# A change to a kernel

A Trainium2 kernel in raw Bass. Each change is traced through the code before it is run; then its result is given, and at the end why.

## The inputs

From the reference program:

~~~python
D_MODEL = 2048
BATCH = 1
SEQ = 256
DEPTH = 2
DEC_BATCH = 8
DEC_SEQ = 1
PAST_LEN = 256
PAGE_SIZE = 128
HS = 64
D_A = D_MODEL // 2
H_A = D_A // HS
R_W = 64
R_A = 64
R_V = 32
GN_EPS = 64e-5
HD = 64
D_B = D_MODEL // 2
H_B = D_B // HD
G_KV = 4
R_Q = H_B // G_KV
KV_W = G_KV * HD
CMP_LEN = 32
CMP_STRIDE = 16
CMP_HID = 128
SEL_LEN = 64
N_TOP = 16
WIN = 512
Q_BLOCK = 32
NUM_BUCKETS = 32
MAX_DIST = 128
SCALE = HD ** -0.5
A_COLS = 4 * D_A + R_W + R_A
B_COLS = 2 * D_B + 6 * KV_W + 3 * H_B
IN_COLS = A_COLS + B_COLS + 2 * D_MODEL
ALPHA = (2 * DEPTH) ** 0.25
BETA = (8 * DEPTH) ** -0.25
LN_EPS = 1e-5
NEG = -1e30
kernel_name = 'hybrid_rwkv7_nsa_decoder_step'
~~~

The reference program's inputs, by name, type and shape:

~~~text
x_prompt: float32 [1, 256, 2048]
x_sample: float32 [8, 1, 2048]
cache_kv: float32 [2, 20, 128, 4, 4, 64]
cache_win_kv: float32 [2, 8, 256, 2, 4, 64]
state_wkv: float32 [2, 8, 16, 64, 64]
state_shift: float32 [2, 8, 4224]
page_table: int32 [8, 2]
w_in: float32 [2, 2048, 11952]
mu_shift: float32 [2, 4224]
rw_w0: float32 [2, 1024]
rw_w2: float32 [2, 64, 1024]
rw_a0: float32 [2, 1024]
rw_a2: float32 [2, 64, 1024]
rw_kk: float32 [2, 1024]
rw_ka: float32 [2, 1024]
rw_rk: float32 [2, 16, 64]
rw_gn_g: float32 [2, 1024]
rw_gn_b: float32 [2, 1024]
rw_v0: float32 [1, 1024]
rw_v1: float32 [1, 1024, 32]
rw_v2: float32 [1, 32, 1024]
cmp_w1: float32 [2, 2, 2048, 128]
cmp_b1: float32 [2, 2, 128]
cmp_w2: float32 [2, 2, 128, 64]
cmp_b2: float32 [2, 2, 64]
rel_bias: float32 [32, 16]
w_up_a: float32 [2, 1024, 2048]
w_up_b: float32 [2, 1024, 2048]
w_out: float32 [2, 2048, 2048]
ln_g: float32 [2, 2048]
ln_b: float32 [2, 2048]
~~~

## The kernel

This version passes the check below. Parts that the changes do not touch are left out, as marked.

~~~python
import math
from contextlib import ExitStack
import numpy as np
import concourse.bass as bass
from concourse import mybir
F32 = mybir.dt.float32
I32 = mybir.dt.int32
ALU = mybir.AluOpType
ACT = mybir.ActivationFunctionType
AX = mybir.AxisListType
P = 128
D = 2048
KT = D // P
SEQ, NB = 256, 8
T = SEQ + NB
DEPTH = 2
HD = 64
NG, NH = 4, 16
R0, K0, V0, LO, Z0 = 0, 8, 16, 24, 25
Q0, KV0, GL, ZB0 = 33, 41, 53, 54
A_TILES = 33
H_TILES = 62
C = 64
NCH = SEQ // C
NPAIR = 8
LEVELS = 5
NBLK = 15
NSQ = NB + 1
KEYS = SEQ + 1
A_COLS = 4224
GL_COL = 6784
TAIL_COL = GL_COL + 48
NEG = -1e30
ALPHA = (2 * DEPTH) ** 0.25
LN_EPS, GN_EPS = 1e-5, 64e-5
DECAY = -math.exp(-0.5)
SCALE = HD ** -0.5
MU, PW0, PA0, PKK, PKA, PRK, PGG, PGB, PV0 = 0, 33, 41, 49, 57, 65, 73, 81, 89
LNG, LNB, CB1, B2K = 97, 113, 129, 131
N_PAR = 132
OM, W0H, A0H, V0H, KA1 = 0, 33, 41, 49, 57
N_DER = 65
IDENT, ONES, BLOCK, STRICT, INCL, LV0 = 0, 1, 2, 3, 4, 5
N_MATS = 11
SEL_W = 98 + P
SELT_C = N_MATS * P + SEQ + 2 + SEL_W
MASK_C = SELT_C + 2 * P
N_CONST = MASK_C + NB * NB
TILES = ([("lo", LO)] + [("v", V0 + i) for i in range(8)] + [("k", K0 + i) for i in range(8)] + [("r", R0 + i) for i in range(8)]
         + [("z", Z0 + i) for i in range(8)] + [("kv", KV0 + i) for i in range(12)] + [("gl", GL)] + [("q", Q0 + i) for i in range(8)]
         + [("zb", ZB0 + i) for i in range(8)] + [("ga", i) for i in range(16)] + [("gb", i) for i in range(16)]
         + [("up", i) for i in range(16)] + [("out", i) for i in range(16)])
N_TILES = len(TILES)
FIRST = {}
for number, (kind, _) in enumerate(TILES):
    FIRST.setdefault(kind, number)
BEHIND = {"low": 12, "bon": 6, "a1": 4, "tok": 10, "x2": 3}
# ... lines 58 to 61 left out
def plan():
    upto = {}
    for L in range(DEPTH):
        first = L * N_TILES * KT
        m = upto[L, "start"] = first + (FIRST["r"] + 1) * KT
        m = upto[L, "ss"] = m + 10
        m = upto[L, "bc"] = m + 10
        for hp in range(NPAIR):
            m = upto[L, hp, "need"] = max(m, first + (FIRST["r"] + hp + 1) * KT)
            for name, n in BEHIND.items():
                m = upto[L, hp, name] = min(m + n, first + FIRST["ga"] * KT)
        upto[L, "mixers"] = first + FIRST["ga"] * KT
        upto[L, "gates"] = first + FIRST["up"] * KT
        upto[L, "up"] = first + FIRST["out"] * KT
        upto[L, "out"] = first + N_TILES * KT
    return upto
UPTO = plan()
def bucket(d):
    if d < 16:
        return max(d, 0)
    return min(31, 16 + int(math.log(d / 16) / math.log(8) * 16 + 1e-9))
def constants():
# ... lines 84 to 91 left out
    scan = np.tile((np.arange(SEQ) % C != 0)[None], (P, 1))
# ... lines 93 to 95 left out
    mask = np.tile(np.eye(NB).reshape(1, NB * NB), (P, 1))
    parts = mats + [scan, rows, sel, selt, mask]
    return np.concatenate([np.asarray(m, np.float32) for m in parts], 1)
class Steps:
    def __init__(self, sem, rounds):
        self.sem, self.value, self.passed, self.names = sem, {}, [0], []
        for it, names in enumerate(rounds):
            for name in names.split():
                self.names.append((it, name))
                self.value[it, name] = len(self.names)
            self.passed.append(len(self.names))
        self.k = 0
    def done(self, ins, it, name):
        assert self.names[self.k] == (it, name), ((it, name), self.names[self.k])
        self.k += 1
        ins.then_inc(self.sem, 1)
def hybrid_trunk(nc, ins, outs):
    (x_t, w_all, par, sht, lora, v2w, v1, b2v, toep, bs, states, c_cmp, c_sel, c_win, w1d, w2d, page_table, c_mats, pick) = ins
    (y_t, kv_t, win_old, wkv_prompt, shift_t, wkv_sample) = outs
    n_phys = c_cmp.shape[1]
    with ExitStack() as ctx:
        def sb(name, shape, dt=F32):
            return ctx.enter_context(nc.sbuf_tensor(name, shape, dt))
        def sem(name):
            return ctx.enter_context(nc.semaphore(name))
        XT = sb("XT", [P, KT, T])
        H = sb("H", [P, H_TILES, T])
        WT = sb("WT", [P, 2, KT, P])
        CM = sb("CM", [P, N_CONST])
        PICK = sb("PICK", [48, 48])
        TOEP = sb("TOEP", [P, NH, 2 * P])
        BS = sb("BS", [NH, KEYS + NBLK])
        PT = sb("PT", [P, DEPTH, N_PAR])
        PD = sb("PD", [P, DEPTH, N_DER])
        SHT = sb("SHT", [P, DEPTH, A_TILES, NB])
        SHO = sb("SHO", [P, A_TILES, NB + 1])
        VF = sb("VF", [P, 8, T])
        VT = sb("VT", [P, 3, 4 * P])
        GT = sb("GT", [P, 2, 48])
        GS = sb("GS", [NH, 3, NB])
        KCT = sb("KCT", [P, 2, NSQ * NBLK])
        KNVC = sb("KNVC", [P, NSQ * 4 * HD])
        KN = KNVC[:, 0:8 * T].rearrange("p (t n) -> p t n", n=T)
        VC = KNVC[0:NBLK, :].rearrange("p (s n) -> p s n", n=4 * HD)
# ... lines 140 to 143 left out
        PAGES = sb("PAGES", [1, 2 * NB], I32)
        ARENA_N = 11860
        ARENA = sb("ARENA", [P, ARENA_N])
        used = [0]
        def fresh():
            used[0] = 0
        def take(rows, *shape):
            n = int(np.prod(shape))
            a = ARENA[0:rows, used[0]:used[0] + n]
            used[0] += n
            assert used[0] <= ARENA_N, used
            if len(shape) == 2:
                a = a.rearrange("p (a b) -> p a b", b=shape[1])
            if len(shape) == 3:
                a = a.rearrange("p (a b c) -> p a b c", b=shape[1], c=shape[2])
            return a
        PB = ctx.enter_context(nc.psum_tensor("PB", [P, 8, 512], F32))
        def cm(i, n=1):
            return CM[:, i * P:(i + n) * P]
        SCAN = CM[:, N_MATS * P:N_MATS * P + SEQ]
        ROWOK = CM[:, N_MATS * P + SEQ:N_MATS * P + SEQ + 1]
        ident = cm(IDENT)
        def to_row(k):
            at = SELT_C - SEL_W + 98 - (32 * (k % 4) + 2 * (k // 4))
            return CM[:, at:at + P]
        def from_row(k):
            j, v = k % 4, k // 4
            return slice(32 * j, 32 * j + 32), CM[32 * j:32 * j + 32, SELT_C + v * P:SELT_C + v * P + P]
        MASK = CM[0:NH, MASK_C:MASK_C + NB * NB].rearrange("p (b n) -> p b n", n=NB)
        fresh()
        TLO, VV1, SQ = take(P, T), take(32, T), take(P, 8, T)
        RN = take(P, T)
        used[0] -= 9 * T
        TH, XX = ARENA[:, used[0]:used[0] + 3 * T].rearrange("p (a b) -> p a b", b=T), take(P, 8, P)
        LW, AV, CS = take(P, T), take(P, 2, T), take(P, SEQ)
        GP, GI = take(P, NCH, C + 1), take(P, SEQ)
        TMP, BB, KP, RK, VS = (take(P, T) for _ in range(5))
        KF = RK
        AR = take(P, NCH, 2, C)
        BT, KTT, BC, KC = (take(P, SEQ) for _ in range(4))
        LT, RB, AK, RKK, YY = (take(P, 4, P) for _ in range(5))
        LM = take(P, 4, P)
        TOK = take(P, 3, 2, P)
        RS, US = take(P, 2, C), take(P, 2, C)
        ST = take(P, 2, P)
        SV = take(P, 6, C)
        fresh()
        S4, M4 = take(P, C, C), take(P, C, C)
        VEC, SA, YS, YS2 = take(P, 6, C), take(P, C), take(P, C), take(C, P)
        fresh()
        SQG, TZ, GNR = take(P, 8, T), take(P, 8, T), take(P, T)
        fresh()
        CTX = take(P, NSQ, NG, P)
        W1D, W2 = take(P, 16, P), take(P, HD)
        HX, HY, HT = take(P, 2, 270), take(P, 2, 270), take(P, 2, 270)
        SG = take(48, T)
        fresh()
        QS, KD, KCD, VG, VCG = take(P, 2, T), take(P, 2, SEQ), take(P, 16), take(P, 4, HD), take(NBLK, HD)
        SS, SC, NM, RSM, RR, CG = take(P, 2, 3 * P), take(P, 2, 16), take(P, 2, 3), take(P, 2, 3), take(P, 2, 3), take(P, 2, 3)
        PTS, PCT = take(P, 2, 3 * P), take(NBLK, SEQ)
        SVB, SVW = take(P, 4, 256), take(P, 4, 256)
        KTS, QALL, QBD = take(P, 4, 2, KEYS), take(P, 32, NB), take(P, 2, NH)
        SAS, SCS, VCB, KCB = take(NH, 2, KEYS), take(NH, 16), take(NBLK, 256), take(P, 2, NBLK)
        NMS, RSS, RRS, CGS = take(NH, 3), take(NH, 3), take(NH, 3), take(NH, 3)
        SNEW = take(NH, 2, NB)
        PTT, PNT, PCC, OALL = take(P, 64), take(NB, 32), take(NBLK, NH), take(P, 32, NB)
        fresh()
        LSQ, LST = take(P, KT, T), take(P, T)
        d_const, d_par, d_toep, d_lora, d_w1, d_page = (sem(n) for n in (
            "const_loaded", "params_loaded", "bias_loaded", "lora_loaded", "cmp_loaded", "pages_loaded"))
        d_state, d_pt = (sem(n) for n in ("states_loaded", "page_table_loaded"))
        d_x = [sem(f"x_loaded{q}") for q in range(4)]
        d_att = [sem("att_loaded0"), sem("att_loaded1")]
        st_shift, st_kv, st_wkv, st_swkv, st_win, st_y = (sem(n) for n in (
            "shift_stored", "kv_stored", "wkv_stored", "sample_wkv_stored", "window_copied", "y_stored"))
        w_in_slot = [[sem(f"weights_in_slot{s}{h}") for h in "ab"] for s in range(2)]
        tile_done = [sem("tile_done0"), sem("tile_done1")]
        tile_out = [sem("tile_out0"), sem("tile_out1")]
        scaled = sem("tile_scaled")
        S = {}
        def steps(phase, rounds, **engines):
            for e, names in engines.items():
                S[phase + "_" + e] = Steps(sem(phase + "_" + e), [names(i) if callable(names) else names for i in range(rounds)])
        lv = range(1, LEVELS + 1)
        ch = range(NCH)
        steps("par", 1, v="om half ka")
# ... lines 230 to 235 left out
        steps("mix", DEPTH, a="tanh v gates pick", t="v0 v1 v2 v3 gates pick", v="gate")
        steps("mixv", DEPTH, a="v0 v1 v2")
        steps("rs", DEPTH, t="vec y", v="vec m1 sa w m2 s1 m3 s2 m4 y y2 out")
        steps("gn", DEPTH, t="mu mu2 var bc bc2", v="yc yc2 eps rs yn yn2 aff bon sz out", a="sq sq2 sqrt tanh")
# ... lines 240 to 246 left out
        steps("zb", DEPTH, a="tanh", v="sz out")
        steps("up", DEPTH * 16, v="a b")
        steps("xa", DEPTH, a="scale")
        steps("ln", DEPTH, t="mu var", v="yc eps rs yn aff", a="sq sqrt")
        def on(eng, key, it, name):
            eng.wait_ge(S[key].sem, S[key].value[it, name])
        def before(eng, key, it):
            if S[key].passed[it]:
                eng.wait_ge(S[key].sem, S[key].passed[it])
        def mark(key, it, ins, name):
            S[key].done(ins, it, name)
        def projected(eng, L, kind, i=0):
            n = L * N_TILES + FIRST[kind] + i
            eng.wait_ge(tile_out[n % 2], n // 2 + 1)
        def all_projected(eng, L, kind, i):
            n = L * N_TILES + FIRST[kind] + i
            eng.wait_ge(tile_out[n % 2], n // 2 + 1)
            eng.wait_ge(tile_out[1 - n % 2], (n - 1) // 2 + 1)
        def a_tile(L, kind, t):
            return VF[:, t - V0, :] if kind == "v" and L == 0 else H[:, t, :]
        block = ctx.enter_context(nc.Block())
        @block.sync
        def _(sp):
            for q in range(4):
                sp.dma_start(XT[:, 4 * q:4 * q + 4, :], x_t[:, 4 * q:4 * q + 4, :]).then_inc(d_x[q], 16)
            for n in range(DEPTH * N_TILES):
                L, i = divmod(n, N_TILES)
                s, u = n % 2, n // 2
                if u:
                    sp.wait_ge(tile_done[s], u)
                for half in range(2):
                    sp.dma_start(WT[:, s, 8 * half:8 * half + 8, :], w_all[L, i, :, 8 * half:8 * half + 8, :]).then_inc(w_in_slot[s][half], 16)
        @block.gpsimd
        def _(po):
            def dma(out, in_, s):
                po.dma_start(out, in_).then_inc(s, 16)
# ... lines 283 to 292 left out
            dma(TOEP[:, :, :], toep, d_toep)
            po.wait_ge(d_pt, 16)
            for L in range(DEPTH):
                dma(win_old[L], c_win[L], st_win)
# ... lines 297 to 309 left out
                on(po, "rw_a", (L + 1) * NPAIR - 1, f"o{NCH - 1}")
                po.wait_ge(st_wkv, (L + 1) * NPAIR * 32)
                dma(S4[:, :, :], states[L], d_state)
                on(po, "rs_v", L, "s2")
                dma(wkv_sample[L], S4[:, :, :], st_swkv)
                on(po, "gn_v", L, "out")
                for kd in range(2):
                    ik = L * 2 + kd
                    if kd:
                        on(po, "cm_t", ik - 1, "out")
                    dma(W1D[:, :, :], w1d[L, kd], d_w1)
                    dma(W2[:, :], w2d[L, kd], d_w1)
# ... lines 322 to 325 left out
                on(po, "cm_v", L * 2 + 1, "out")
# ... lines 327 to 337 left out
            dma(y_t, XT[:, :, :], st_y)
            po.wait_ge(st_y, 16)
            po.wait_ge(st_shift, DEPTH * 16)
            po.wait_ge(st_kv, DEPTH * 16)
            po.wait_ge(st_win, DEPTH * 16)
            po.wait_ge(st_wkv, DEPTH * NPAIR * 32)
            po.wait_ge(st_swkv, DEPTH * 16)
        @block.tensor
        def _(pe):
            mm, tr = nc.tensor.matmul, nc.tensor.transpose
            at = [0]
            def transpose(out, in_):
                return tr(out, in_, ident[0:in_.shape[0], 0:in_.shape[0]])
            def project(*place):
                while at[0] < UPTO[place]:
                    n, k = divmod(at[0], KT)
                    L, i = divmod(n, N_TILES)
                    kind, t = TILES[i]
                    s, u = n % 2, n // 2
                    if k == 0:
                        pe.wait_ge(w_in_slot[s][0], 16 * (u + 1))
                        if u:
                            pe.wait_ge(tile_out[s], u)
                        if kind == "lo" and L:
                            on(pe, "ln_v", L - 1, "aff")
                        if kind == "out" and t < 2:
                            all_projected(pe, L, "up", 15)
                    if n == 0 and k % 4 == 0:
                        pe.wait_ge(d_x[k // 4], 16)
                    if k == 8:
                        pe.wait_ge(w_in_slot[s][1], 16 * (u + 1))
                    m, bank, start, stop = P, 6 + s, k == 0, k == KT - 1
                    if kind == "up":
                        x = H[:, (Z0 if k < 8 else ZB0 - 8) + k, :]
                        bank, start, stop = (6 if k < 8 else 4) + s, k % 8 == 0, k % 8 == 7
                    elif kind == "out":
                        x = H[:, k, :]
                    else:
                        x = XT[:, k, :]
                        m = 48 if kind == "gl" else P
                    ins = mm(PB[0:m, bank, 0:T], WT[:, s, k, 0:m], x, start=start, stop=stop)
                    if k == KT - 1:
                        ins.then_inc(tile_done[s], 1)
                    at[0] += 1
            for L in range(DEPTH):
# ... lines 383 to 409 left out
                    def wait(*pairs):
                        for key, name in pairs:
                            on(pe, key, it, name)
# ... lines 413 to 505 left out
                for n, t in enumerate((6, 7, 10, 11)):
# ... lines 507 to 513 left out
                on(pe, "mix_v", L, "gate")
# ... lines 515 to 520 left out
                for q in range(6):
                    ins = transpose(PB[0:C, q // 4, (q % 4) * P:(q % 4) * P + P], SV[:, q, :])
                mark("rs_t", L, ins, "vec")
                on(pe, "rs_v", L, "y2")
                on(pe, "mix_a", L, "v")
# ... lines 526 to 531 left out
                on(pe, "gn_v", L, "yc")
# ... lines 533 to 535 left out
                on(pe, "gn_a", L, "sq")
# ... lines 537 to 541 left out
                on(pe, "gn_v", L, "rs")
# ... lines 543 to 546 left out
                on(pe, "gn_v", L, "yn")
# ... lines 548 to 551 left out
                on(pe, "gn_v", L, "yn2")
                for kd in range(2):
                    ik = L * 2 + kd
                    on(pe, "cm_a", ik, "ctx")
                    pe.wait_ge(d_w1, (ik + 1) * 32)
                    pe.wait_ge(d_page, (ik + 1) * NB * 32)
                    for s in range(16):
                        for gp in range(2):
# ... lines 560 to 562 left out
                    on(pe, "cm_v", ik, "g")
                    hx = HX.rearrange("p a (s g n) -> p a s g n", g=2, n=NBLK)
# ... lines 565 to 574 left out
                for g2 in range(2):
                    it = L * 2 + g2
                    for e in range(2):
                        for j in range(4):
# ... lines 579 to 595 left out
                            on(pe, "ap_v", it, f"ps{e}{j}")
# ... lines 597 to 602 left out
                            on(pe, "ap_a", it, f"pt{e}{j}")
# ... lines 604 to 611 left out
                before(pe, "ap_v", L * 2 + 2)
                for b in range(NB):
# ... lines 614 to 625 left out
                    on(pe, "as_v", it, "ps")
# ... lines 627 to 632 left out
                    on(pe, "as_a", it, "pt")
# ... lines 634 to 643 left out
                on(pe, "zb_v", L, "out")
# ... lines 645 to 657 left out
        def _(sc):
            act = nc.scalar.activation
            at = [0]
            def copy(out, in_):
                return act(out, in_, ACT.Copy)
            def take_out(*place):
                while (at[0] + 1) * KT <= UPTO[place]:
                    n = at[0]
                    L, i = divmod(n, N_TILES)
                    kind, t = TILES[i]
                    s, u = n % 2, n // 2
                    at[0] += 1
                    if kind in ("up", "out"):
                        continue
                    sc.wait_ge(tile_done[s], u + 1)
                    psum = PB[:, 6 + s, 0:T]
                    if kind in ("lo", "v", "k", "r", "z"):
                        if kind == "lo" and L == 0:
                            on(sc, "par_v", 0, "om")
                        act(a_tile(L, kind, t), psum, ACT.Copy, scale=PD[:, L, OM + t:OM + t + 1]).then_inc(scaled, 1)
                    elif kind in ("kv", "q", "zb"):
                        copy(H[:, t, :], psum).then_inc(tile_out[s], 1)
                    elif kind == "gl":
                        copy(H[0:48, t, :], PB[0:48, 6 + s, 0:T]).then_inc(tile_out[s], 1)
                    else:
                        if kind == "gb" and t == 0:
                            sc.wait_ge(st_kv, 16 * (L + 1))
                        act(H[:, t if kind == "ga" else Q0 + t, :], psum, ACT.Tanh, scale=0.5).then_inc(tile_out[s], 1)
            for L in range(DEPTH):
# ... lines 687 to 701 left out
                    def wait(*pairs):
                        for key, name in pairs:
                            on(sc, key, it, name)
# ... lines 705 to 756 left out
                if L:
                    before(sc, "as_t", L * NB)
                for n in range(4):
# ... lines 760 to 762 left out
                    if n < 3:
                        mark("mixv_a", L, ins, f"v{n}")
                mark("mix_a", L, ins, "v")
# ... lines 766 to 769 left out
                sc.wait_ge(st_swkv, (L + 1) * 16)
# ... lines 771 to 774 left out
                on(sc, "gn_v", L, "eps")
                mark("gn_a", L, act(GNR[:, :], GNR[:, :], ACT.Sqrt), "sqrt")
                mark("gn_a", L, act(TZ[:, :, :], H[:, Z0:Z0 + 8, :], ACT.Tanh, scale=0.5), "tanh")
                on(sc, "gn_v", L, "out")
                for kd in range(2):
                    ik = L * 2 + kd
                    if kd:
                        on(sc, "cm_t", ik - 1, "out")
                    for g in range(NG):
                        tile = H[(g % 2) * HD:(g % 2) * HD + HD, KV0 + 2 * kd + g // 2, 0:SEQ].rearrange("p (n two) -> p two n", two=2)
                        for par in range(2):
                            ins = copy(CTX[par * HD:par * HD + HD, NB, g, :], tile[:, par, :])
                    mark("cm_a", ik, ins, "ctx")
                    on(sc, "cm_v", ik, "x4")
                    mark("cm_a", ik, act(HT[:, :, :], HY[:, :, :], ACT.Tanh, scale=0.7978845608028654), "th")
                for g2 in range(2):
                    it = L * 2 + g2
                    for e in range(2):
# ... lines 793 to 807 left out
                        for j in range(4):
# ... lines 809 to 816 left out
                            on(sc, "ap_t", it, f"pt{e}{j}")
                            mark("ap_a", it, copy(PTS[:, :, :], PB[:, 3:5, 0:3 * P]), f"pt{e}{j}")
                for b in range(NB):
# ... lines 820 to 826 left out
                    on(sc, "as_t", it, "pt")
# ... lines 828 to 830 left out
                on(sc, "as_v", (L + 1) * NB - 1, "o")
# ... lines 832 to 842 left out
        def _(ve):
            tt, ts, stt = nc.vector.tensor_tensor, nc.vector.tensor_scalar, nc.vector.scalar_tensor_tensor
            cp, red, recip = nc.vector.tensor_copy, nc.vector.tensor_reduce, nc.vector.reciprocal
            at, mixed = [0], [0]
            def spread(a, *shape):
                return a.broadcast_to(list(shape))
            def mix(*place):
                while (at[0] + 1) * KT <= UPTO[place]:
                    n = at[0]
# ... lines 852 to 869 left out
            for L in range(DEPTH):
                def own(key, name):
                    on(ve, key, L, name)
# ... lines 873 to 892 left out
                for hp in range(NPAIR):
                    it = L * NPAIR + hp
                    def wait(*names):
                        for n in names:
                            key, name = n if isinstance(n, tuple) else ("rw_v", n)
                            on(ve, key, it, name)
                    def v(name, ins):
                        mark("rw_v", it, ins, name)
                    def par(col):
                        return PT[:, L, col + hp:col + hp + 1]
# ... lines 903 to 946 left out
                    def masked(out, bank, x, m):
                        for q in range(2):
                            src = PB[:, bank + q, :].rearrange("p (a c x n) -> p x a c n", a=2, x=2, n=C)[:, x]
                            ins = tt(o4(out[:, 2 * q:2 * q + 2]), src, spread(m4(m), P, 2, 2, C), ALU.mult)
                        return ins
# ... lines 952 to 980 left out
                    if it:
                        ve.wait_ge(st_wkv, it * 32)
                    v("st", nc.vector.memset(ST[:, :, :], 0.0))
                    for c in ch:
# ... lines 985 to 1001 left out
                across = lambda q: spread(VEC[:, q:q + 1, :], P, C, C)
                down = lambda x: spread(x.unsqueeze(2), P, C, C)
                s4, m4_ = S4[:, :, :], M4[:, :, :]
                ve.wait_ge(d_state, (L + 1) * 16)
                own("rs_v", "vec")
                mark("rs_v", L, tt(m4_, s4, across(4), ALU.mult), "m1")
                own("rs_v", "m1")
                mark("rs_v", L, red(SA[:, :], m4_, AX.X, ALU.add), "sa")
                mark("rs_v", L, tt(s4, s4, across(1), ALU.mult), "w")
                own("rs_v", "w")
                mark("rs_v", L, tt(m4_, down(SA[:, :]), across(5), ALU.mult), "m2")
                own("rs_v", "m2")
                mark("rs_v", L, tt(s4, s4, m4_, ALU.subtract), "s1")
                own("rs_v", "s1")
                mark("rs_v", L, tt(m4_, down(VEC[:, 3, :]), across(2), ALU.mult), "m3")
                own("rs_v", "m3")
                mark("rs_v", L, tt(s4, s4, m4_, ALU.add), "s2")
                own("rs_v", "s2")
                mark("rs_v", L, tt(m4_, s4, across(0), ALU.mult), "m4")
                own("rs_v", "m4")
                mark("rs_v", L, red(YS[:, :], m4_, AX.X, ALU.add), "y")
                own("rs_v", "y")
# ... lines 1024 to 1055 left out
                    def wait2(*pairs):
                        for key, name in pairs:
                            on(ve, key, ik, name)
# ... lines 1059 to 1080 left out
                    def wait3(*pairs):
                        for key, name in pairs:
                            on(ve, key, it, name)
# ... lines 1084 to 1134 left out
                    def wait4(*pairs):
                        for key, name in pairs:
                            on(ve, key, it, name)
# ... lines 1138 to 1179 left out
                for i in range(16):
# ... lines 1181 to 1183 left out
                    ga, gb = H[:, i, :], H[:, Q0 + i, :]
                    ve.wait_ge(tile_done[s], u + 1)
                    if i == 0:
                        all_projected(ve, L, "gb", 15)
                    mark("up_v", it, stt(ga, ga, 1.0, PB[:, 6 + s, 0:T], ALU.add, ALU.mult), "a")
                    mark("up_v", it, stt(gb, gb, 1.0, PB[:, 4 + s, 0:T], ALU.add, ALU.mult), "b")
                    on(ve, "up_v", it, "b")
                    tt(ga, ga, gb, ALU.add).then_inc(tile_out[s], 1)
                own("xa_a", "scale")
                for i in range(16):
                    n = L * N_TILES + FIRST["out"] + i
                    s, u = n % 2, n // 2
                    x = XT[:, i, :]
                    ve.wait_ge(tile_done[s], u + 1)
                    stt(x, PB[:, 6 + s, 0:T], 0.5, x, ALU.mult, ALU.add).then_inc(tile_out[s], 1)
                own("ln_t", "mu")
                mark("ln_v", L, stt(XT[:, :, :], spread(PB[:, 0:1, 0:T], P, KT, T), -1.0 / D, XT[:, :, :], ALU.mult, ALU.add), "yc")
# ... lines 1201 to 1219 left out
    for n, (kind, t) in enumerate(TILES):
# ... lines 1221 to 1238 left out
    v0 = np.broadcast_to(i["rw_v0"], (DEPTH, 8 * P))
# ... lines 1240 to 1273 left out
    pick = np.zeros((48, 3, 16), f)
# ... lines 1275 to 1294 left out
OUTPUTS = [(P, KT, T), (DEPTH, P, 12, T), (DEPTH, NB, P, 4, 256), (DEPTH, NPAIR, P, C), (DEPTH, P, A_TILES, NB + 1),
           (DEPTH, P, C, C)]
def kernel(**inputs):
# ... lines 1298 to 1301 left out
    arrays, ins, outs = {}, [], []
    for name, a in packed({k: _np.asarray(v) for k, v in inputs.items()}).items():
        arrays[f"in_{name}"] = a
        ins.append(nc.dram_tensor(f"in_{name}", a.shape, mybir.dt.from_np(a.dtype), kind="ExternalInput").ap())
    for i, shape in enumerate(OUTPUTS):
        outs.append(nc.dram_tensor(f"out_{i}", shape, F32, kind="ExternalOutput").ap())
# ... lines 1308 to 1311 left out
~~~

## The check

Each version is built for the chip and then run in the instruction-level simulator with its race detector on. The run must end, and the outputs must be finite and agree with the reference within bounds. A version can fail by a data race, a semaphore race, a deadlock, NaN or inf, wrong values, a read of memory that it has not written, or a refusal by the build. The simulator fills memory that was never written with NaN and refuses most reads of bytes that still belong to an earlier tile.

## Change 1, to the kernel above

~~~diff
--- before.py
+++ after.py
@@ -48,17 +48,24 @@
 N_CONST = MASK_C + NB * NB
 TILES = ([("lo", LO)] + [("v", V0 + i) for i in range(8)] + [("k", K0 + i) for i in range(8)] + [("r", R0 + i) for i in range(8)]
          + [("z", Z0 + i) for i in range(8)] + [("kv", KV0 + i) for i in range(12)] + [("gl", GL)] + [("q", Q0 + i) for i in range(8)]
-         + [("zb", ZB0 + i) for i in range(8)] + [("ga", i) for i in range(16)] + [("gb", i) for i in range(16)]
+         + [("zb", ZB0 + i) for i in range(8)] + [("gb", i) for i in range(16)] + [("ga", i) for i in range(16)]
          + [("up", i) for i in range(16)] + [("out", i) for i in range(16)])
 N_TILES = len(TILES)
 FIRST = {}
 for number, (kind, _) in enumerate(TILES):
     FIRST.setdefault(kind, number)
+GB_AT = [*range(V0, V0 + 9), KV0 + 6, KV0 + 7, KV0 + 10, KV0 + 11, GL, KV0, KV0 + 1]
 BEHIND = {"low": 12, "bon": 6, "a1": 4, "tok": 10, "x2": 3}
 BEHIND.update({f"y{j}": 2 for j in range(1, LEVELS + 1)})
 BEHIND.update({f"z{j}": 4 for j in range(1, LEVELS + 1)})
 for chunk in range(NCH):
     BEHIND.update({f"r{chunk}": 2, f"u{chunk}": 2, f"s{chunk}": 3})
+BEHIND_MIX = {"v0": 5, "v1": 5, "v2": 5, "v3": 5, "vec": 110, "mu": 4, "mu2": 5, "sq": 0, "var": 16, "gbc": 5, "bc2": 26,
+              "h0": 12, "out0": 48, "h1": 12, "out1": 0}
+for head in range(NH):
+    BEHIND_MIX.update({f"sc{head}": 6, f"pt{head}": 3, f"o{head}": 2})
+for sample in range(NB):
+    BEHIND_MIX.update({f"sc_s{sample}": 4, f"pt_s{sample}": 2, f"o_s{sample}": 2})
 def plan():
     upto = {}
     for L in range(DEPTH):
@@ -69,8 +76,10 @@
         for hp in range(NPAIR):
             m = upto[L, hp, "need"] = max(m, first + (FIRST["r"] + hp + 1) * KT)
             for name, n in BEHIND.items():
-                m = upto[L, hp, name] = min(m + n, first + FIRST["ga"] * KT)
-        upto[L, "mixers"] = first + FIRST["ga"] * KT
+                m = upto[L, hp, name] = min(m + n, first + FIRST["gb"] * KT)
+        m = upto[L, "mixers"] = first + FIRST["gb"] * KT
+        for name, n in BEHIND_MIX.items():
+            m = upto[L, name] = min(m + n, first + FIRST["up"] * KT)
         upto[L, "gates"] = first + FIRST["up"] * KT
         upto[L, "up"] = first + FIRST["out"] * KT
         upto[L, "out"] = first + N_TILES * KT
@@ -188,15 +197,14 @@
         ST = take(P, 2, P)
         SV = take(P, 6, C)
         fresh()
-        S4, M4 = take(P, C, C), take(P, C, C)
+        S4, M4 = take(P, C, C), take(P, C // 2, C)
         VEC, SA, YS, YS2 = take(P, 6, C), take(P, C), take(P, C), take(C, P)
+        CTX = take(P, NSQ, NG, P)
+        W2, SG = take(P, HD), take(48, T)
         fresh()
-        SQG, TZ, GNR = take(P, 8, T), take(P, 8, T), take(P, T)
-        fresh()
-        CTX = take(P, NSQ, NG, P)
-        W1D, W2 = take(P, 16, P), take(P, HD)
+        TZ, W1D, SQG, GNR = take(P, 8, T), take(P, 16, P), take(P, 8, T), take(P, T)
+        used[0] -= 9 * T
         HX, HY, HT = take(P, 2, 270), take(P, 2, 270), take(P, 2, 270)
-        SG = take(48, T)
         fresh()
         QS, KD, KCD, VG, VCG = take(P, 2, T), take(P, 2, SEQ), take(P, 16), take(P, 4, HD), take(NBLK, HD)
         SS, SC, NM, RSM, RR, CG = take(P, 2, 3 * P), take(P, 2, 16), take(P, 2, 3), take(P, 2, 3), take(P, 2, 3), take(P, 2, 3)
@@ -211,7 +219,8 @@
         LSQ, LST = take(P, KT, T), take(P, T)
         d_const, d_par, d_toep, d_lora, d_w1, d_page = (sem(n) for n in (
             "const_loaded", "params_loaded", "bias_loaded", "lora_loaded", "cmp_loaded", "pages_loaded"))
-        d_state, d_pt = (sem(n) for n in ("states_loaded", "page_table_loaded"))
+        d_state = [sem("states_loaded0"), sem("states_loaded1")]
+        d_pt, d_w2 = sem("page_table_loaded"), sem("cmp_out_loaded")
         d_x = [sem(f"x_loaded{q}") for q in range(4)]
         d_att = [sem("att_loaded0"), sem("att_loaded1")]
         st_shift, st_kv, st_wkv, st_swkv, st_win, st_y = (sem(n) for n in (
@@ -233,10 +242,10 @@
               a="th exp sv tok x2 " + " ".join(f"y{j}" for j in lv) + " " + " ".join(f"r{c} u{c} o{c}" for c in ch),
               v=lambda it: ("lw one gate cum " + ("vd vg vm " if it >= NPAIR else "") + "kb kf kp rk at rt bt kt bc kc bon lt rb ak rkk x0 x1 lm1 "
                             + " ".join(f"lm{j + 1} z{j}" for j in range(1, LEVELS)) + f" z{LEVELS} st " + " ".join(f"s{c}" for c in ch)))
-        steps("mix", DEPTH, a="tanh v gates pick", t="v0 v1 v2 v3 gates pick", v="gate")
-        steps("mixv", DEPTH, a="v0 v1 v2")
-        steps("rs", DEPTH, t="vec y", v="vec m1 sa w m2 s1 m3 s2 m4 y y2 out")
-        steps("gn", DEPTH, t="mu mu2 var bc bc2", v="yc yc2 eps rs yn yn2 aff bon sz out", a="sq sq2 sqrt tanh")
+        steps("mix", DEPTH, a="tanh gates pick", t="v0 v1 v2 v3 gates pick", v="gate")
+        steps("mixv", DEPTH, a="v0 v1 v2 v3")
+        steps("rs", DEPTH, t="vec y", v="vec " + " ".join(f"m1{h} sa{h} w{h} m2{h} s1{h} m3{h} s2{h} m4{h} y{h}" for h in range(2)) + " y2 out")
+        steps("gn", DEPTH, t="mu mu2 var bc bc2", v="yc yc2 eps rs yn yn2 aff bon sz out", a="sq sq2 tanh sqrt")
         steps("cm", DEPTH * 2, a="ctx th", t="h out", v="x x2 x3 x4 g out")
         steps("ap", DEPTH * 2, a=" ".join(f"stg{e} " + " ".join(f"exp{e}{j} pt{e}{j}" for j in range(4)) for e in range(2)),
               t=" ".join(f"sc{e}{j} pt{e}{j} o{e}{j}" for e in range(2) for j in range(4)),
@@ -309,20 +318,28 @@
                 before(po, "rw_t", (L + 1) * NPAIR)
                 on(po, "rw_a", (L + 1) * NPAIR - 1, f"o{NCH - 1}")
                 po.wait_ge(st_wkv, (L + 1) * NPAIR * 32)
-                dma(S4[:, :, :], states[L], d_state)
-                on(po, "rs_v", L, "s2")
-                dma(wkv_sample[L], S4[:, :, :], st_swkv)
-                on(po, "gn_v", L, "out")
-                for kd in range(2):
-                    ik = L * 2 + kd
-                    if kd:
-                        on(po, "cm_t", ik - 1, "out")
-                    dma(W1D[:, :, :], w1d[L, kd], d_w1)
-                    dma(W2[:, :], w2d[L, kd], d_w1)
+                halves = [slice(h * C // 2, (h + 1) * C // 2) for h in range(2)]
+                for h, i in enumerate(halves):
+                    dma(S4[:, i, :], states[L, :, i, :], d_state[h])
+                def load_pages(kd):
                     for b in range(NB):
                         for pg in range(2):
                             page = po.value_load(PAGES[0:1, b * 2 + pg:b * 2 + pg + 1], min_val=0, max_val=n_phys - 1)
                             dma(CTX[:, b, :, pg * HD:pg * HD + HD], c_cmp[L, page, kd], d_page)
+                on(po, "rs_t", L, "vec")
+                dma(W2[:, :], w2d[L, 0], d_w2)
+                load_pages(0)
+                for h, i in enumerate(halves):
+                    on(po, "rs_v", L, f"s2{h}")
+                    dma(wkv_sample[L, :, i, :], S4[:, i, :], st_swkv)
+                on(po, "rs_v", L, "out")
+                po.wait_ge(st_swkv, (L + 1) * 32)
+                dma(W1D[:, :, :], w1d[L, 0], d_w1)
+                on(po, "cm_t", L * 2, "h")
+                dma(W1D[:, :, :], w1d[L, 1], d_w1)
+                load_pages(1)
+                on(po, "cm_t", L * 2, "out")
+                dma(W2[:, :], w2d[L, 1], d_w2)
                 on(po, "cm_v", L * 2 + 1, "out")
                 for b in range(NB):
                     it = L * NB + b
@@ -341,7 +358,7 @@
             po.wait_ge(st_kv, DEPTH * 16)
             po.wait_ge(st_win, DEPTH * 16)
             po.wait_ge(st_wkv, DEPTH * NPAIR * 32)
-            po.wait_ge(st_swkv, DEPTH * 16)
+            po.wait_ge(st_swkv, DEPTH * 32)
         @block.tensor
         def _(pe):
             mm, tr = nc.tensor.matmul, nc.tensor.transpose
@@ -503,6 +520,9 @@
                 project(L, "mixers")
                 on(pe, "rw_a", (L + 1) * NPAIR - 1, f"o{NCH - 1}")
                 on(pe, "rw_v", (L + 1) * NPAIR - 1, f"s{NCH - 1}")
+                for q in range(6):
+                    ins = transpose(PB[0:C, q // 4, (q % 4) * P:(q % 4) * P + P], SV[:, q, :])
+                mark("rs_t", L, ins, "vec")
                 for n, t in enumerate((6, 7, 10, 11)):
                     projected(pe, L, "kv", t)
                     if n:
@@ -511,6 +531,7 @@
                         transpose(PB[:, 2, q * P:q * P + P], H[:, KV0 + t, q * P:q * P + P])
                     ins = transpose(PB[0:NB, 2, SEQ:SEQ + P], H[:, KV0 + t, SEQ:T])
                     mark("mix_t", L, ins, f"v{n}")
+                    project(L, f"v{n}")
                 on(pe, "mix_v", L, "gate")
                 for t in range(2):
                     ins = transpose(PB[:, 4, t * 48:t * 48 + 48], SG[:, t * P:t * P + P])
@@ -518,49 +539,54 @@
                 for b in range(3):
                     ins = mm(PB[0:NH, 5, b * NB:b * NB + NB], PICK[:, b * NH:b * NH + NH], SG[:, SEQ:T], start=True, stop=True)
                 mark("mix_t", L, ins, "pick")
-                for q in range(6):
-                    ins = transpose(PB[0:C, q // 4, (q % 4) * P:(q % 4) * P + P], SV[:, q, :])
-                mark("rs_t", L, ins, "vec")
+                project(L, "vec")
                 on(pe, "rs_v", L, "y2")
-                on(pe, "mix_a", L, "v")
+                on(pe, "mixv_a", L, "v3")
                 mark("rs_t", L, transpose(PB[:, 2, 0:C], YS2[:, :]), "y")
                 on(pe, "mix_a", L, "pick")
                 on(pe, "rs_v", L, "out")
                 for k in range(6):
                     ins = mm(PB[:, k, 0:T], cm(BLOCK), H[:, R0 + k, :], start=True, stop=True)
                 mark("gn_t", L, ins, "mu")
+                project(L, "mu")
                 on(pe, "gn_v", L, "yc")
                 for k in range(6, 8):
                     ins = mm(PB[:, k - 6, 0:T], cm(BLOCK), H[:, R0 + k, :], start=True, stop=True)
                 mark("gn_t", L, ins, "mu2")
+                project(L, "mu2")
                 on(pe, "gn_a", L, "sq")
                 for k in range(8):
                     if k == 6:
                         on(pe, "gn_a", L, "sq2")
                     ins = mm(PB[:, 2, 0:T], to_row(k), SQG[:, k, :], start=k == 0, stop=k == 7)
                 mark("gn_t", L, ins, "var")
+                project(L, "var")
                 on(pe, "gn_v", L, "rs")
                 for k in range(6):
                     rows, sel = from_row(k)
                     ins = mm(PB[:, k, 0:T], sel, GNR[rows, :], start=True, stop=True)
                 mark("gn_t", L, ins, "bc")
+                project(L, "gbc")
                 on(pe, "gn_v", L, "yn")
                 for k in range(6, 8):
                     rows, sel = from_row(k)
                     ins = mm(PB[:, k - 6, 0:T], sel, GNR[rows, :], start=True, stop=True)
                 mark("gn_t", L, ins, "bc2")
+                project(L, "bc2")
                 on(pe, "gn_v", L, "yn2")
                 for kd in range(2):
                     ik = L * 2 + kd
                     on(pe, "cm_a", ik, "ctx")
-                    pe.wait_ge(d_w1, (ik + 1) * 32)
+                    pe.wait_ge(d_w1, (ik + 1) * 16)
                     pe.wait_ge(d_page, (ik + 1) * NB * 32)
                     for s in range(16):
                         for gp in range(2):
                             ins = mm(PB[:, gp, 0:2 * NSQ * NBLK], W1D[:, s, :],
                                      CTX[:, :, 2 * gp:2 * gp + 2, s:s + 8 * (NBLK - 1) + 1:8], start=s == 0, stop=s == 15)
                     mark("cm_t", ik, ins, "h")
+                    project(L, f"h{kd}")
                     on(pe, "cm_v", ik, "g")
+                    pe.wait_ge(d_w2, (ik + 1) * 16)
                     hx = HX.rearrange("p a (s g n) -> p a s g n", g=2, n=NBLK)
                     if kd == 0:
                         for g in range(NG):
@@ -572,6 +598,7 @@
                                 ins = mm(PB[0:NBLK, 1 + s // 2, (s % 2) * 256 + g * HD:(s % 2) * 256 + g * HD + HD],
                                          hx[:, g // 2, s, g % 2, :], W2[:, :], start=True, stop=True)
                     mark("cm_t", ik, ins, "out")
+                    project(L, f"out{kd}")
                 for g2 in range(2):
                     it = L * 2 + g2
                     for e in range(2):
@@ -593,6 +620,8 @@
                                 ins = mm(PB[:, 2, t * 16:t * 16 + NBLK], QS[rj, j // 2, t * P:t * P + P], KCD[rj, 0:NBLK],
                                          start=True, stop=True)
                             mark("ap_t", it, ins, f"sc{e}{j}")
+                            head = g2 * 8 + e * 4 + j
+                            project(L, f"sc{head}")
                             on(pe, "ap_v", it, f"ps{e}{j}")
                             for br in range(2):
                                 for q in range(3):
@@ -600,6 +629,7 @@
                             for t in range(2):
                                 ins = transpose(PB[0:NBLK, 2, 256 + t * P:256 + t * P + P], SC[:, t, 0:NBLK])
                             mark("ap_t", it, ins, f"pt{e}{j}")
+                            project(L, f"pt{head}")
                             on(pe, "ap_a", it, f"pt{e}{j}")
                             on(pe, "ap_v", it, f"pt{e}{j}")
                             o = PB[rj, 5, 0:SEQ]
@@ -609,6 +639,7 @@
                                 mm(o, VG[:, 2 * br, :], PTS[:, br, 0:SEQ], start=br == 0, stop=False)
                                 mm(PB[rj, 5, P:SEQ], VG[:, 2 * br + 1, :], PTS[:, br, SEQ:3 * P], start=False, stop=False)
                             mark("ap_t", it, mm(o, VCG[:, :], PCT[:, :], start=False, stop=True), f"o{e}{j}")
+                            project(L, f"o{head}")
                 before(pe, "ap_v", L * 2 + 2)
                 for b in range(NB):
                     it = L * NB + b
@@ -623,6 +654,7 @@
                     for t in range(2):
                         ins = mm(PB[0:NH, 2, 0:NBLK], QBD[:, t, :], KCB[:, t, :], start=t == 0, stop=t == 1)
                     mark("as_t", it, ins, "sc")
+                    project(L, f"sc_s{b}")
                     on(pe, "as_v", it, "ps")
                     for br in range(2):
                         for pg in range(2):
@@ -630,6 +662,7 @@
                         transpose(PB[0:NB, 3, 64 + br * NH:64 + br * NH + NH], SNEW[:, br, :])
                     ins = transpose(PB[0:NBLK, 3, 96:96 + NH], SCS[:, 0:NBLK])
                     mark("as_t", it, ins, "pt")
+                    project(L, f"pt_s{b}")
                     on(pe, "as_a", it, "pt")
                     for t in range(2):
                         o = PB[:, 4, t * NH:t * NH + NH]
@@ -641,6 +674,7 @@
                             mm(o, VT[0:NB, 2, (2 * br + t) * P:(2 * br + t) * P + P], PNT[:, br * NH:br * NH + NH], start=False, stop=False)
                         ins = mm(o, VCB[:, t * P:t * P + P], PCC[:, :], start=False, stop=True)
                     mark("as_t", it, ins, "o")
+                    project(L, f"o_s{b}")
                 on(pe, "zb_v", L, "out")
                 on(pe, "gn_v", L, "out")
                 project(L, "gates")
@@ -680,9 +714,12 @@
                     elif kind == "gl":
                         copy(H[0:48, t, :], PB[0:48, 6 + s, 0:T]).then_inc(tile_out[s], 1)
                     else:
-                        if kind == "gb" and t == 0:
+                        if kind == "gb" and t == 9:
+                            on(sc, "mix_t", L, "v3")
                             sc.wait_ge(st_kv, 16 * (L + 1))
-                        act(H[:, t if kind == "ga" else Q0 + t, :], psum, ACT.Tanh, scale=0.5).then_inc(tile_out[s], 1)
+                        if kind == "ga" and t == 0:
+                            on(sc, "gn_v", L, "out")
+                        act(H[:, t if kind == "ga" else GB_AT[t], :], psum, ACT.Tanh, scale=0.5).then_inc(tile_out[s], 1)
             for L in range(DEPTH):
                 if L:
                     sc.wait_ge(st_shift, 16 * L)
@@ -754,39 +791,49 @@
                 before(sc, "rw_t", (L + 1) * NPAIR)
                 before(sc, "rw_v", (L + 1) * NPAIR)
                 mark("mix_a", L, act(SG[:, :], H[0:48, GL, :], ACT.Tanh, scale=0.5), "tanh")
+                def stage_rows(kd):
+                    for g in range(NG):
+                        tile = H[(g % 2) * HD:(g % 2) * HD + HD, KV0 + 2 * kd + g // 2, 0:SEQ].rearrange("p (n two) -> p two n", two=2)
+                        for par in range(2):
+                            ins = copy(CTX[par * HD:par * HD + HD, NB, g, :], tile[:, par, :])
+                    mark("cm_a", L * 2 + kd, ins, "ctx")
+                on(sc, "rs_t", L, "vec")
+                stage_rows(0)
                 if L:
                     before(sc, "as_t", L * NB)
                 for n in range(4):
                     on(sc, "mix_t", L, f"v{n}")
                     copy(VT[:, 0:2, n * P:n * P + P], PB[:, 2, 0:SEQ].rearrange("p (t n) -> p t n", n=P))
                     ins = copy(VT[0:NB, 2, n * P:n * P + P], PB[0:NB, 2, SEQ:SEQ + P])
-                    if n < 3:
-                        mark("mixv_a", L, ins, f"v{n}")
-                mark("mix_a", L, ins, "v")
+                    mark("mixv_a", L, ins, f"v{n}")
+                    take_out(L, f"v{n}")
                 on(sc, "mix_t", L, "gates")
                 mark("mix_a", L, copy(GT.rearrange("p a b -> p (a b)"), PB[:, 4, 0:96]), "gates")
                 on(sc, "mix_t", L, "pick")
                 mark("mix_a", L, copy(GS.rearrange("p a b -> p (a b)"), PB[0:NH, 5, 0:24]), "pick")
-                sc.wait_ge(st_swkv, (L + 1) * 16)
+                take_out(L, "vec")
+                take_out(L, "mu")
                 on(sc, "gn_v", L, "yc")
                 mark("gn_a", L, act(SQG[:, 0:6, :], H[:, 0:6, :], ACT.Square), "sq")
                 on(sc, "gn_v", L, "yc2")
                 mark("gn_a", L, act(SQG[:, 6:8, :], H[:, 6:8, :], ACT.Square), "sq2")
+                take_out(L, "mu2")
+                sc.wait_ge(st_swkv, (L + 1) * 32)
+                mark("gn_a", L, act(TZ[:, :, :], H[:, Z0:Z0 + 8, :], ACT.Tanh, scale=0.5), "tanh")
                 on(sc, "gn_v", L, "eps")
                 mark("gn_a", L, act(GNR[:, :], GNR[:, :], ACT.Sqrt), "sqrt")
-                mark("gn_a", L, act(TZ[:, :, :], H[:, Z0:Z0 + 8, :], ACT.Tanh, scale=0.5), "tanh")
+                for name in ("var", "gbc", "bc2"):
+                    take_out(L, name)
                 on(sc, "gn_v", L, "out")
                 for kd in range(2):
                     ik = L * 2 + kd
                     if kd:
-                        on(sc, "cm_t", ik - 1, "out")
-                    for g in range(NG):
-                        tile = H[(g % 2) * HD:(g % 2) * HD + HD, KV0 + 2 * kd + g // 2, 0:SEQ].rearrange("p (n two) -> p two n", two=2)
-                        for par in range(2):
-                            ins = copy(CTX[par * HD:par * HD + HD, NB, g, :], tile[:, par, :])
-                    mark("cm_a", ik, ins, "ctx")
+                        on(sc, "cm_t", ik - 1, "h")
+                        stage_rows(1)
                     on(sc, "cm_v", ik, "x4")
                     mark("cm_a", ik, act(HT[:, :, :], HY[:, :, :], ACT.Tanh, scale=0.7978845608028654), "th")
+                    take_out(L, f"h{kd}")
+                    take_out(L, f"out{kd}")
                 for g2 in range(2):
                     it = L * 2 + g2
                     for e in range(2):
@@ -814,8 +861,12 @@
                                     ins = act(SS[:, br, w], SS[:, br, w], ACT.Exp, bias=NM[:, t, br + 1:br + 2],
                                               accum_out=RSM[:, t, br + 1:br + 2])
                             mark("ap_a", it, ins, f"exp{e}{j}")
+                            head = g2 * 8 + e * 4 + j
+                            take_out(L, f"sc{head}")
                             on(sc, "ap_t", it, f"pt{e}{j}")
                             mark("ap_a", it, copy(PTS[:, :, :], PB[:, 3:5, 0:3 * P]), f"pt{e}{j}")
+                            take_out(L, f"pt{head}")
+                            take_out(L, f"o{head}")
                 for b in range(NB):
                     it = L * NB + b
                     on(sc, "as_v", it, "max")
@@ -824,10 +875,13 @@
                         ins = act(SAS[:, br, :], SAS[:, br, :], ACT.Exp, bias=NMS[:, br + 1:br + 2],
                                   accum_out=RSS[:, br + 1:br + 2])
                     mark("as_a", it, ins, "exp")
+                    take_out(L, f"sc_s{b}")
                     on(sc, "as_t", it, "pt")
                     copy(PTT[:, :], PB[:, 3, 0:64])
                     copy(PNT[:, :], PB[0:NB, 3, 64:96])
                     mark("as_a", it, copy(PCC[:, :], PB[0:NBLK, 3, 96:96 + NH]), "pt")
+                    take_out(L, f"pt_s{b}")
+                    take_out(L, f"o_s{b}")
                 on(sc, "as_v", (L + 1) * NB - 1, "o")
                 mark("zb_a", L, act(TZ[:, :, :], H[:, ZB0:ZB0 + 8, :], ACT.Tanh, scale=0.5), "tanh")
                 on(sc, "zb_v", L, "out")
@@ -999,28 +1053,30 @@
                     cp(VEC[a * C:a * C + C, 0:4, :], PB[0:C, 0, :].rearrange("p (q n) -> p q n", n=P)[:, :, a * C:a * C + C])
                     ins = cp(VEC[a * C:a * C + C, 4:6, :], PB[0:C, 1, 0:2 * P].rearrange("p (q n) -> p q n", n=P)[:, :, a * C:a * C + C])
                 mark("rs_v", L, ins, "vec")
-                across = lambda q: spread(VEC[:, q:q + 1, :], P, C, C)
-                down = lambda x: spread(x.unsqueeze(2), P, C, C)
-                s4, m4_ = S4[:, :, :], M4[:, :, :]
-                ve.wait_ge(d_state, (L + 1) * 16)
                 own("rs_v", "vec")
-                mark("rs_v", L, tt(m4_, s4, across(4), ALU.mult), "m1")
-                own("rs_v", "m1")
-                mark("rs_v", L, red(SA[:, :], m4_, AX.X, ALU.add), "sa")
-                mark("rs_v", L, tt(s4, s4, across(1), ALU.mult), "w")
-                own("rs_v", "w")
-                mark("rs_v", L, tt(m4_, down(SA[:, :]), across(5), ALU.mult), "m2")
-                own("rs_v", "m2")
-                mark("rs_v", L, tt(s4, s4, m4_, ALU.subtract), "s1")
-                own("rs_v", "s1")
-                mark("rs_v", L, tt(m4_, down(VEC[:, 3, :]), across(2), ALU.mult), "m3")
-                own("rs_v", "m3")
-                mark("rs_v", L, tt(s4, s4, m4_, ALU.add), "s2")
-                own("rs_v", "s2")
-                mark("rs_v", L, tt(m4_, s4, across(0), ALU.mult), "m4")
-                own("rs_v", "m4")
-                mark("rs_v", L, red(YS[:, :], m4_, AX.X, ALU.add), "y")
-                own("rs_v", "y")
+                for h in range(2):
+                    i = slice(h * C // 2, (h + 1) * C // 2)
+                    s4, m4_ = S4[:, i, :], M4[:, :, :]
+                    across = lambda q: spread(VEC[:, q:q + 1, :], P, C // 2, C)
+                    down = lambda x: spread(x[:, i].unsqueeze(2), P, C // 2, C)
+                    ve.wait_ge(d_state[h], (L + 1) * 16)
+                    mark("rs_v", L, tt(m4_, s4, across(4), ALU.mult), f"m1{h}")
+                    own("rs_v", f"m1{h}")
+                    mark("rs_v", L, red(SA[:, i], m4_, AX.X, ALU.add), f"sa{h}")
+                    mark("rs_v", L, tt(s4, s4, across(1), ALU.mult), f"w{h}")
+                    own("rs_v", f"w{h}")
+                    mark("rs_v", L, tt(m4_, down(SA), across(5), ALU.mult), f"m2{h}")
+                    own("rs_v", f"m2{h}")
+                    mark("rs_v", L, tt(s4, s4, m4_, ALU.subtract), f"s1{h}")
+                    own("rs_v", f"s1{h}")
+                    mark("rs_v", L, tt(m4_, down(VEC[:, 3, :]), across(2), ALU.mult), f"m3{h}")
+                    own("rs_v", f"m3{h}")
+                    mark("rs_v", L, tt(s4, s4, m4_, ALU.add), f"s2{h}")
+                    own("rs_v", f"s2{h}")
+                    mark("rs_v", L, tt(m4_, s4, across(0), ALU.mult), f"m4{h}")
+                    own("rs_v", f"m4{h}")
+                    mark("rs_v", L, red(YS[:, i], m4_, AX.X, ALU.add), f"y{h}")
+                    own("rs_v", f"y{h}")
                 cp(YS2[:, 0:C], YS[0:C, :])
                 mark("rs_v", L, cp(YS2[:, C:P], YS[C:P, :]), "y2")
                 own("rs_t", "y")
@@ -1181,10 +1237,10 @@
                     n = L * N_TILES + FIRST["up"] + i
                     s, u = n % 2, n // 2
                     it = L * 16 + i
-                    ga, gb = H[:, i, :], H[:, Q0 + i, :]
+                    ga, gb = H[:, i, :], H[:, GB_AT[i], :]
                     ve.wait_ge(tile_done[s], u + 1)
                     if i == 0:
-                        all_projected(ve, L, "gb", 15)
+                        all_projected(ve, L, "ga", 15)
                     mark("up_v", it, stt(ga, ga, 1.0, PB[:, 6 + s, 0:T], ALU.add, ALU.mult), "a")
                     mark("up_v", it, stt(gb, gb, 1.0, PB[:, 4 + s, 0:T], ALU.add, ALU.mult), "b")
                     on(ve, "up_v", it, "b")
~~~

### Trace

1. The diff in order.
- TILES puts gb before ga. GB_AT gives gb sixteen H tiles. BEHIND_MIX adds interleave points, and plan() chains them.
- Arena: M4 is halved. CTX, W2 and SG move behind YS2. TZ, W1D, SQG and GNR start at 0, with HX/HY/HT over SQG.
- Semaphores: d_state becomes two, d_w2 is new, st_swkv counts 32 a layer.
- Steps: mix_a loses v, mixv_a gains v3, rs_v is split per half, and gn_a puts tanh before sqrt.
- gpsimd: state halves, early W2 and pages, W1D later, kd=1 reloads after "h".
- tensor: rs_t "vec" comes earlier (banks 0,1), with many project calls on banks 6,7.
- scalar: stage_rows and take_out calls, with new guards for gb 9 and ga 0.
- vector: the state update runs in two halves, and the up phase reads GB_AT and waits for ga 15.

2. GB_AT. V0=16 gives 16..24, then 47, 48, 51, 52, 53, 41, 42: nine, four, one and two, so sixteen distinct tiles. None is in 0..15 (ga), 25..32 (Z0), 33..40 (Q0) or 54..61 (ZB0). Tiles 43..46, 49 and 50 stay intact.

3. Plan counts, relative to FIRST["gb"]*KT: v3 20, vec 130, mu 134, mu2 139, var 155, gbc 160, bc2 186, h0 198, out0 246, h1 258, out1 258. Sixteen heads of 11 give 434, and eight samples of 8 give 498, below 512. "gates" takes the rest. The names do not collide with "start", "ss", "bc", "up" or "out".

4. Is a gb destination still being read? gb0 leaves at "v3", after `before(sc, "rw_v", (L + 1) * NPAIR)` and the rw_t one, so rwkv readers of 16..24 are finished. gb9 (tile 47) leaves at "gbc", behind `on(sc, "mix_t", L, "v3")` and st_kv, so the value transposes and the store are finished. gb13 (53) follows the SG tanh on scalar, and mix_t "pick" has long passed. gb14 (41) leaves at out0 and gb15 (42) at h1. Both follow stage_rows(0), whose mark cm_a "ctx" PE waited for before "h", and scalar waited for x4, which follows h. Closed for the printed readers. The gn bonus and attention output lines are left out, so whether they use tiles 0..24 cannot be read here.

5. ga0 leaves at the earliest after 272 instructions, inside the heads, and `on(sc, "gn_v", L, "out")` orders it after group norm's use of H[0..15].

6. Arena sums, in elements. The old rwkv layout has TH at 528, LT at 5972, LM from 8532, TOK to 9812, ST 10068..10324 and SV 10324..10708. New: S4 0..4096, M4 to 6144, VEC to 6528, SA to 6592, YS to 6656, YS2 to 6784, CTX to 11392, W2 to 11456, SG to 11720. The limit is 11860, so it fits. Second view: TZ 0..2112, W1D to 4160, SQG to 6272, GNR to 6536; HX/HY/HT 4160..5780, clear of CTX.

7. Early CTX page DMAs cover SV and ST. gpsimd has `on(po, "rs_t", L, "vec")`, which follows PE's waits for the last rw_a o3 and rw_v s3 and its own SV reads. The ST store is covered by the st_wkv wait. stage_rows(0) writes slot 8, 10880..11392, past SV, and waits too. SG starts at 11456, beyond every rwkv buffer. Closed.

8. Is the moved "vec" safe in PSUM? It writes banks 0,1 after the o3/s3 waits; value transposes use bank 2. VEC at 6144 lies over LT/RB, whose reads (LT's on vector, RB's on PE) precede rs_t "vec". Later `on(pe, "mixv_a", L, "v3")` frees bank 2 for "y", and mix_a "pick" plus rs_v "out" free banks 0..5 for gn.

9. State halves. Half 0: d_state[0] reaches 16(L+1) with its one DMA per layer, so no shared count. m10 writes M4, sa0 reads it, own("w0") covers sa0 before m20 rewrites M4; m30 waits s10; y0 reads M4 and own("y0") precedes m11. Half 1 repeats on S4[:,32:64]. The Trainium skill's DVE page warns that the drain does not protect same-engine read-after-write; each chained read here has a wait. The store of half h waits s2h, after which nothing writes that half until W1D or TZ.

10. W1D 2112..4160 covers the S4 tail and M4's first 64 elements. `on(po, "rs_v", L, "out")` and `po.wait_ge(st_swkv, (L + 1) * 32)` close it. TZ has the same st_swkv wait on scalar. Both stores share one semaphore, but only the full sum is awaited: layer 0 at 32, layer 1 at 64. SQG over M4 and VEC comes after gn_v "yc", which is after y1. GNR over VEC/SA is written after var. HX over SQG is written after cm_t "h", hence after var.

11. Compression counts. d_page: 16 DMAs are 256, equal to NB*32; the second load waits cm_t "h", so increments cannot mix. d_w1 has 16 per ik, and the reload waits "h" too. d_w2 has 16 per ik, and the reload waits "out". cm_a order ctx, th, ctx, th matches the calls. stage_rows(1) waits cm_t "h", so CTX slot 8 is free.

12. Do tensor and scalar lock? gb2 in "vec" needs tile_out of gb0, taken at "v3". gb3..gb7 are drained in take_out(vec), which scalar reaches after mix_t "pick", marked before project(vec). gb11 in bc2 needs gb9 (finished at 160), drained at gbc, which follows sqrt. gb14 at out0 needs gb12, finished in the same call; scalar reaches take_out(out0) after "th", needing only "h". For kd=1, PE waits for ctx, W1D and pages, which all hang on the first "h". Each head drains after its own ap_a mark, and o needs ap_v pt besides. gn_a's tanh waits for stores that depend only on s2 and on gpsimd, whose earlier wait is rs_t "vec". No cycle appears. The st_kv store is issued in left-out lines.

13. The steps key mix_a "v" is gone. The printed user moved to mixv_a v3; uses in left-out lines cannot be read.

14. Projection now runs beside attention on banks 6,7. Printed attention accesses stay in banks 1..5 (cm "out" reaches 1+8//2=5), and gn keeps to 0..5. Some score lines are left out.

15. Up phase. `all_projected(ve, L, "ga", 15)` names the last gate tile and its predecessor of the other parity, so all gates have landed. Reads use GB_AT[i], the same map as the writer.

16. Weighing: no printed line gives a fault. The riskiest new access is the page DMA over SV, closed by `on(po, "rs_t", L, "vec")`; next is gb into the V and KV tiles, closed by the rw and mix_t/st_kv waits. The remaining doubt lies in left-out readers of H and banks 6,7. The forecast is that the version passes.

Verdict before the run: it passes the check (chance of passing: 84 in 100).

### Result

The version passed the check. It also gave the right result on a Trainium2 chip.

## Why change 1 passed

A near version failed with a data race:

~~~text
RaceCondition: Single-core race (core 0)
WRITE(ARENA) without proper synchronization with prior op READ(ARENA) which is PE instruction #2110, but this WRITE is only synchronized with PE instructions through #2072. The current op is SDMA packets on SWDGE queue 0 (qPoolDynamic) engines 0,1,2,3,4,5,6,7,8,9,10,11,12,13,14,15 (#47 on engine 0).
Prior Instruction I-5171 :  PE Matmult out=[dt.float32@PB_set:[[4096, 64], [1, 128]]] in=[dt.float32@CM_set:[[2212, 128], [1, 128]], dt.float32@ARENA_set+10324:[[11860, 128], [1, 64]]] start_tensor_calc=True stop_tensor_calc=True is_transpose=True tile_size=(128, 64) tile_position=(0, 0) 
[cut]
~~~

From that version to this one:

~~~diff
--- before.py
+++ after.py
@@ -327,4 +327,5 @@
                             page = po.value_load(PAGES[0:1, b * 2 + pg:b * 2 + pg + 1], min_val=0, max_val=n_phys - 1)
                             dma(CTX[:, b, :, pg * HD:pg * HD + HD], c_cmp[L, page, kd], d_page)
+                on(po, "rs_t", L, "vec")
                 dma(W2[:, :], w2d[L, 0], d_w2)
                 load_pages(0)
@@ -520,4 +521,7 @@
                 on(pe, "rw_a", (L + 1) * NPAIR - 1, f"o{NCH - 1}")
                 on(pe, "rw_v", (L + 1) * NPAIR - 1, f"s{NCH - 1}")
+                for q in range(6):
+                    ins = transpose(PB[0:C, q // 4, (q % 4) * P:(q % 4) * P + P], SV[:, q, :])
+                mark("rs_t", L, ins, "vec")
                 for n, t in enumerate((6, 7, 10, 11)):
                     projected(pe, L, "kv", t)
@@ -536,7 +540,4 @@
                     ins = mm(PB[0:NH, 5, b * NB:b * NB + NB], PICK[:, b * NH:b * NH + NH], SG[:, SEQ:T], start=True, stop=True)
                 mark("mix_t", L, ins, "pick")
-                for q in range(6):
-                    ins = transpose(PB[0:C, q // 4, (q % 4) * P:(q % 4) * P + P], SV[:, q, :])
-                mark("rs_t", L, ins, "vec")
                 project(L, "vec")
                 on(pe, "rs_v", L, "y2")
@@ -797,4 +798,5 @@
                             ins = copy(CTX[par * HD:par * HD + HD, NB, g, :], tile[:, par, :])
                     mark("cm_a", L * 2 + kd, ins, "ctx")
+                on(sc, "rs_t", L, "vec")
                 stage_rows(0)
                 if L:
~~~

The riskiest place is the early page load. `CTX` starts at element 6784 with 512 elements per slot, so slot 6 (9856..10368) and slot 7 (10368..10880) cover `SV` (10324..10708). The six vector transposes still read `SV` after the rwkv loop.

In the near version gpsimd issued `load_pages(0)` with no wait on those transposes, which came after the "pick" matmuls. Its earlier waits cover the rwkv steps and the `ST` stores, but none of these reads. The message shows this: the prior read is a transpose at `ARENA_set+10324` with 64 columns, which is `SV[:, 0, :]`. The write is a Pool-queue DMA ordered only through PE #2072, while the read is #2110. It is likely a slot 6 page, the first in issue order to reach `SV`; the message gives no write offset.

Here `on(po, "rs_t", L, "vec")` stands before `dma(W2...)` and `load_pages(0)`, and its increment sits on the last of the six transposes. The Trainium skill's TensorE page says matmuls complete in program order, so one increment covers all six.

Moving the transposes ahead of the value transposes lets that wait be met earlier. The scalar wait stands before the writes of slot 8 (10880..11392), which lies beyond `SV`; the version without it alone is not run.

The deciding rule comes from the code's overlap and the message: a DMA write needs a semaphore path from another engine's last read.

The trace in hindsight. The forecast was right. Step 7 decided it: it names the page DMAs over `SV` and closes them with the same gpsimd wait that the near version lacks. Its offsets recount correctly from the `take` calls. One detail of step 14 is wrong: the printed accesses do not all stay in banks 1..5, since the cm "h" matmuls write `PB[:, gp, ...]`, banks 0 and 1. That does not touch banks 6,7, so its conclusion stands. Steps 4, 13 and 14 rested partly on left-out readers of `H`, users of mix_a "v" and score lines, and step 12 on the unseen st_kv store. The pass settles these for the simulator, and the right result on the chip agrees for that run.

To carry over. When loads into an overlaid arena are issued earlier, compute which older views the new destination covers, and check that the issuing queue waits on a semaphore raised at or after the last read of each.
